# A change to a kernel

A Trainium2 kernel in raw Bass. Each change is traced through the code before it is run; then its result is given, and at the end why.

## The inputs

From the reference program:

~~~python
D_MODEL = 1024
BATCH = 1
SEQ = 256
DEPTH = 2
EPS = 1e-6
A_GROUPS = 4
A_GROUP_DIM = 128
A_CHUNK = 128
A_WIDTH = A_GROUPS * A_GROUP_DIM
B_WINDOWS = (2, 4, 8, 16)
B_GROUPS = 4
B_GROUP_DIM = 128
B_WIDTH = B_GROUPS * B_GROUP_DIM
C_HEADS = 8
C_HEAD = 64
C_WIDTH = C_HEADS * C_HEAD
C_DECAY_LORA = 64
C_AAA_LORA = 64
C_GATE_LORA = 128
C_LORA = C_DECAY_LORA + C_AAA_LORA + C_GATE_LORA
C_PROJ = 3 * C_WIDTH + C_LORA
C_GN_EPS = 64e-5
D_HEADS = 8
D_HEAD = 64
D_WIDTH = D_HEADS * D_HEAD
D_GROUPS = 2
D_STATE = 128
D_CONV = 4
D_CHUNK = 128
D_CONV_DIM = D_WIDTH + 2 * D_GROUPS * D_STATE
N_BRANCH = 4
BRANCH_WIDTH = 512
IN_SPLITS = (2 * A_WIDTH, B_WIDTH, C_PROJ, D_WIDTH, D_CONV_DIM, D_HEADS, N_BRANCH * D_MODEL)
IN_DIM = sum(IN_SPLITS)
D_FF = 3584
N_EXPERTS = 8
TOP_K = 2
N_DENSE = (DEPTH + 1) // 2
N_MOE = DEPTH // 2
kernel_name = 'hybrid_gated_4mixer_moe_trunk'
F32 = jnp.float32
~~~

The reference program's inputs, by name, type and shape:

~~~text
x: float32 [1, 256, 1024]
norm_mix_g: float32 [2, 1024]
w_in: float32 [2, 1024, 8968]
a_ln_g: float32 [2, 512]
a_ln_b: float32 [2, 512]
a_w_s: float32 [2, 4, 128, 128]
a_b_s: float32 [2, 4, 128]
b_w_pool: float32 [2, 4, 128, 128]
b_scale: float32 [2, 512]
c_mix: float32 [2, 1792]
c_w0: float32 [2, 512]
c_w2: float32 [2, 64, 512]
c_a0: float32 [2, 512]
c_a2: float32 [2, 64, 512]
c_g2: float32 [2, 128, 512]
c_k_k: float32 [2, 512]
c_k_a: float32 [2, 512]
c_r_k: float32 [2, 8, 64]
c_ln_g: float32 [2, 512]
c_ln_b: float32 [2, 512]
d_conv_w: float32 [2, 4, 1024]
d_conv_b: float32 [2, 1024]
d_dt_bias: float32 [2, 8]
d_a_log: float32 [2, 8]
d_skip: float32 [2, 8]
d_norm_g: float32 [2, 512]
w_branch: float32 [2, 4, 512, 1024]
w_out: float32 [2, 1024, 1024]
norm_ffn_g: float32 [2, 1024]
ffn_w_gate: float32 [1, 1024, 3584]
ffn_w_up: float32 [1, 1024, 3584]
ffn_w_down: float32 [1, 3584, 1024]
moe_router: float32 [1, 1024, 8]
moe_w_gate: float32 [1, 8, 1024, 3584]
moe_w_up: float32 [1, 8, 1024, 3584]
moe_w_down: float32 [1, 8, 3584, 1024]
norm_final_g: float32 [1024]
~~~

## The kernel

This version passes the check below. Parts that the changes do not touch are left out, as marked.

~~~python
from contextlib import ExitStack
import concourse.bass as bass
from concourse import mybir
F32 = mybir.dt.float32
F32R = mybir.dt.float32r
ALU = mybir.AluOpType
ACT = mybir.ActivationFunctionType
AX_X = mybir.AxisListType.X
P = 128
T = 256
D = 1024
DT = D // P
L = 2
NCH = T // P
FF = 3584
FT = FF // P
# ... lines 17 to 22 stand in the diff
CW = BLK * P
RING = 7
# ... lines 25 to 28 left out
Z_UNITS = [("zg", 0), ("zg", 1), ("xbc", 0), ("xbc", 1), ("xbc", 2), ("xbc", 3), ("v", 0), ("v", 1), ("u", 0), ("u", 1),
           ("b", 0), ("b", 1)] + [("c", i) for i in range(CT // 2)]
NZ = len(Z_UNITS)
NS = 12
MERGE_ORDER = [0, 1, 3, 2]
# ... lines 34 to 41 stand in the diff
SIDE += [("mu", 4), ("va", 4)]
N_OUT = DT // 2
N_MIX = NZ + N_MERGE + N_OUT
N_GU = FT
# ... lines 46 to 51 left out
N_CHUNKS = MOE0 + E * N_FFN
# ... lines 53 to 72 left out
    _n += _k
NSW = _n
# ... lines 75 to 96 stand in the diff
for _s in range(STEPS - 2):
    G_USES += [(("gate", _s, 0), 0), (("gate", _s, 1), 1), (("pj", _s, 0), 2), (("pj", _s, 1), 3)]
# ... lines 99 to 115 left out
def trunk(nc, x_in, stream, pp_in, cc_in, sw_in, rep_in, out):
    with ExitStack() as ctx:
# ... lines 118 to 131 left out
        small = sb("small", [P, 256])
        arena_at = -(-nc.sbuf_base // 32) * 32
        arena = sb("arena", [P, 28264])
        def part(name, at, shape):
# ... lines 136 to 143 left out
        def const(name, n=P):
            return cc[:, CC[name]:CC[name] + n]
        def par(l, name, j=0, rows=P):
            return pp[0:rows, l, PP[name] + j:PP[name] + j + 1]
        def over(ap, n):
            return ap.unsqueeze(1).to_broadcast([ap.shape[0], n, ap.shape[1]])
        def along(ap, w):
            return ap.unsqueeze(2).to_broadcast([ap.shape[0], ap.shape[1], w])
        ident, ones, heads = const("ident"), const("ones"), const("heads")
# ... lines 153 to 166 left out
        xd = tiles(17808, 2, 512)
        btok = tiles(18832, 2, P)
        xde = area(19088, 512)
        mT = tiles(19600, H, P)
        seg = tiles(20624, H, P)
        cs = tiles(21648, H, P)
        st = tiles(22672, 2, T)
# ... lines 174 to 176 left out
        ar = area(13928, 2048).rearrange("p (j c a t) -> p j c a t", j=4, c=NCH, a=2)
        nb = tiles(15976, 4)
        ka = tiles(17000, 4)
        cv = tiles(18024, 2, 512)
        kbt = tiles(19048, 2, 512)
        sc = area(20072, 4096).rearrange("p (h a t) -> p h a t", h=H, a=4)
# ... lines 183 to 185 left out
        xx = tiles(7696, H, P)
        zz = tiles(8720, H, P)
# ... lines 188 to 192 left out
        w_log, c_sum, aa, kk = (tiles(20072 + i * 1024, 4) for i in range(4))
        e_in, e_neg, e_ex = (tiles(7696 + i * 1024, 4) for i in range(3))
        k2 = tiles(24168, 4)
        tmp1 = tiles(18024, 4)
        tmp2 = tiles(19048, 4)
        sg = area(25192, 1024).rearrange("p (b f) -> p b f", b=2)
        mg = tiles(26216, DT)
        def sg_of(step, i):
            return area(4096 + 512 * i, 512) if step == STEPS - 1 else sg[:, i, :]
# ... lines 202 to 229 left out
        chunks_used = sem("chunks_used")
# ... lines 231 to 238 left out
        merged = sem("merged")
# ... lines 240 to 246 left out
        v_seq = sem("v_seq")
        a_seq = sem("a_seq")
        p_seq = sem("p_seq")
        out_stored = sem("out_stored")
        S = {n: sem(n) for n in (
# ... lines 252 to 258 stand in the diff
        flag = ctx.enter_context(nc.sbuf_tensor("flag", [P, 2], mybir.dt.int32))
        def filled(eng, l, stage):
            bank, n = M_PLAN[stage]
            eng.wait_ge(m_filled[bank], l * M_TOTAL[bank] + n)
        def m_free(eng, l, stage):
            bank, n = M_PLAN[stage]
            if l * M_TOTAL[bank] + n > 1:
                eng.wait_ge(m_drained[bank], l * M_TOTAL[bank] + n - 1)
        def m_done(eng, l, stage):
            bank, n = M_PLAN[stage]
            eng.wait_ge(m_drained[bank], l * M_TOTAL[bank] + n)
        def g_free(eng, l, unit):
            bank, n = G_PLAN[unit]
            if l * G_TOTAL[bank] + n > 1:
                eng.wait_ge(g_drained[bank], l * G_TOTAL[bank] + n - 1)
# ... lines 274 to 276 left out
        def mb(stage):
            return mbank[M_PLAN[stage][0]]
        def gb(unit):
            return gbank[G_PLAN[unit][0]]
        def chunk0(l):
            return l * MIX1
        def unit_chunk(l, unit):
            c = chunk0(l)
            if unit == ("v", 0):
                unit = ("v", 1)
# ... lines 287 to 296 left out
            def add(self, ins, s):
                ins.then_inc(s, 1)
                self.n[id(s)] = self.n.get(id(s), 0) + 1
            def step(self, ins, s=None):
                s = s or self.own
                self.add(ins, s)
                self.eng.wait_ge(s, self.n[id(s)])
# ... lines 304 to 333 left out
        def _(pe):
            pe.wait_ge(consts_in, 32)
            def mm(o, a, b, start=True, stop=True):
                return pe.matmul(o, a, b, start=start, stop=stop, skip_group_check=True)
# ... lines 338 to 341 left out
            def chunk(n):
                pe.wait_ge(landed[n % RING], 16 * (n // RING + 1))
                return ring[:, n % RING, :].rearrange("p (b m) -> p b m", b=BLK)
            def fill(l, stage, last):
                last.then_inc(m_filled[M_PLAN[stage][0]], 1)
# ... lines 347 to 357 left out
            def turn(l, stage, parts):
                m_free(pe, l, stage)
                for i, src in enumerate(parts):
                    last = pe.transpose(mb(stage)[:, i * P:(i + 1) * P], src, ident)
                fill(l, stage, last)
            def project(l, lo, hi):
                for n in range(lo, hi):
                    name, i = Z_UNITS[n]
                    slot = (chunk0(l) + n) % RING
                    if n < NS:
                        pe.wait_ge(low_ready, l * (NS + N_FFN) + n + 1)
                        low = ring_low[:, slot, :].rearrange("p (b m) -> p b m", b=BLK)
                        high = w_high[:, n % 2, :].rearrange("p (b m) -> p b m", b=BLK)
                    else:
                        w = chunk(chunk0(l) + n)
                    if name == "v":
                        if i == 0:
                            g_free(pe, l, ("v", 0))
                            g_free(pe, l, ("v", 1))
                        wl = ring_low[:, slot, :].rearrange("p (k f) -> p k f", k=4)
                        wh = w_high[:, n % 2, :].rearrange("p (k f) -> p k f", k=4)
                        for c in range(NCH):
                            for k in range(4):
                                tc = slice(c * P, (c + 1) * P)
                                last = three(gb(("v", c))[:, :], h_high[:, 4 * i + k, tc], h_low[:, 4 * i + k, tc],
                                             wh[:, k, :], wl[:, k, :], i == 0 and k == 0, i == 1 and k == 3)
                    else:
                        g_free(pe, l, (name, i))
                        for j in range(2):
                            for k in range(DT):
                                if n == 0 and j == 0 and k % 2 == 0:
                                    pe.wait_ge(S["h_split"], 8 * l + k // 2 + 1)
                                o = gb((name, i))[:, j * T:(j + 1) * T]
                                if n < NS:
                                    last = three(o, high[:, DT * j + k, :], low[:, DT * j + k, :], h_high[:, k, :], h_low[:, k, :],
                                                 k == 0, k == DT - 1)
                                else:
                                    last = mm(o, w[:, DT * j + k, :], h[:, k, :], k == 0, k == DT - 1)
                    last.then_inc(chunks_used, 1)
                    if n == 1:
                        pe.wait_ge(layer_in, 32 * (l + 1))
                        pe.wait_ge(all_consts_in, 16)
                        m_free(pe, l, "dt")
                        for k in range(DT):
                            last = mm(mb("dt")[0:H, 0:T], sw[:, SW["dt"] + H * k:SW["dt"] + H * (k + 1)], h[:, k, :],
                                      k == 0, k == DT - 1)
                        fill(l, "dt", last)
            def mixer_d_rows(l):
# ... lines 406 to 422 left out
                fill(l, "dtT", last)
                for i in range(4):
                    m_free(pe, l, f"row{i}")
                    for j in range(2):
# ... lines 427 to 452 stand in the diff
            seg4 = tiles(20840, 4)
            def mixer_a(l):
                pe.wait_ge(S["wm_ready"], l + 1)
                for c in range(NCH):
                    pe.wait_ge(S["vn_ready"], NCH * l + c + 1)
                    m_free(pe, l, f"a{c}")
                    for g in range(4):
                        last = mm(mb(f"a{c}")[:, g * P:(g + 1) * P], vtok[:, c, g * P:(g + 1) * P],
                                  sw[:, SW["w_s"] + g * P:SW["w_s"] + (g + 1) * P])
                    fill(l, f"a{c}", last)
# ... lines 463 to 465 left out
            def mixer_c(l):
                def side(point):
                    merge_quarters(l, *SIDE_AT[point])
# ... lines 469 to 476 left out
                pe.wait_ge(S["krsq"], l + 1)
                two_banks(l, "ss", lambda j: heads, lambda j: tmp1[:, j, :])
                side("bo")
                pe.wait_ge(S["rk_ready"], l + 1)
# ... lines 481 to 484 left out
                pe.wait_ge(S["ab_ready"], l + 1)
                turn(l, "kt", [ka[:, j, 0:P] for j in range(4)])
                turn(l, "nt", [nb[:, j, 0:P] for j in range(4)])
                for c in range(NCH):
                    tc = slice(c * P, (c + 1) * P)
# ... lines 490 to 506 stand in the diff
                            if v:
                                m_done(pe, l, f"x{q}{v - 1}{c}")
# ... lines 509 to 516 stand in the diff
                                last = mm(mb(f"t{q}{v}{c}")[:, i * P:(i + 1) * P], sc[:, s_, 0, :], xx[:, s_, :])
# ... lines 518 to 527 stand in the diff
                            for i in range(4):
                                s_ = 4 * q + i
                                o = mb(st_)[:, i * P:(i + 1) * P]
                                last = mm(o, zz[:, s_, :], tt[:, s_, :]) if v < LEVELS - 1 else mm(o, tt[:, s_, :], zz[:, s_, :])
# ... lines 532 to 537 left out
                    for q in range(2):
                        m_free(pe, l, f"W{q}{c}")
                        for i in range(4):
                            slot = 4 * q + i
                            hd = HEADS[slot]
# ... lines 543 to 582 left out
            def merge_quarters(l, lo, hi):
                for n in range(lo, hi):
# ... lines 585 to 593 left out
                    else:
# ... lines 595 to 607 left out
                        for k in range(4):
                            last = mm(gb(("pj", step, part // 2))[:, (part % 2) * T:(part % 2 + 1) * T], w[:, 4 * part + k, :],
                                      ys[branch][:, k, :], k == 0, k == 3)
                    if part == 3:
# ... lines 612 to 627 stand in the diff
                    if j % 2 == 0:
                        pe.wait_ge(sq_ready, 4 * n + j // 2 + 1)
                    last = mm(mb(stage)[:, 0:T], ones, sq[:, j, :], j == 0, j == DT - 1)
# ... lines 631 to 660 left out
            def expert_chunk(e, n):
                slot = (N_CHUNKS + n) % RING
# ... lines 663 to 698 left out
            def experts():
# ... lines 700 to 702 left out
                with pe.Fori(0, E) as e:
                    groups = e * GROUPS
                    for n in range(N_FFN):
# ... lines 706 to 713 left out
                        for k in range(4):
# ... lines 715 to 719 left out
                            else:
                                kt = 2 * (n - N_GU) + k // 2
# ... lines 722 to 783 left out
            rt_comb = rt[:, 0:2 * E].rearrange("p (c e) -> p c e", c=NCH)
            for l in range(L):
# ... lines 786 to 797 stand in the diff
                merge(l)
# ... lines 799 to 818 left out
        def _(act):
            q = Count(act, a_seq)
            A = nc.scalar.activation
            act.wait_ge(consts_in, 32)
            eps = cc[:, CC["eps"]:CC["eps"] + 1]
            gn_eps = cc[:, CC["gn_eps"]:CC["gn_eps"] + 1]
            def drain(l, stage, ins):
                q.add(ins, m_drained[M_PLAN[stage][0]])
# ... lines 827 to 833 left out
            def evacuate(l, units):
                for unit in units:
                    name, i = unit
                    act.wait_ge(chunks_used, unit_chunk(l, unit) + 1)
                    src = gb(unit)[:, :]
                    two = src.rearrange("p (j t) -> p j t", j=2)
                    if name == "zg":
                        ins = A(zg[:, 2 * i:2 * i + 2, :], two, ACT.Silu)
                    elif name == "xbc":
                        ins = A(xbc[:, 2 * i:2 * i + 2, 3:T + 3], two, ACT.Copy)
                    elif name == "v":
                        ins = A(vtok[:, i, :], src, ACT.Gelu_apprx_tanh)
                    elif name == "u":
                        ins = A(u[:, 2 * i:2 * i + 2, :], two, ACT.Gelu_apprx_tanh)
                    elif name == "b":
                        ins = A(zb[:, 2 * i:2 * i + 2, 16:T + 16], two, ACT.Copy)
                    else:
                        ins = A(zc[:, 2 * i:2 * i + 2, 1:T + 1], two, ACT.Copy)
                    q.add(ins, g_drained[G_PLAN[unit][0]])
            def mixer_d_dt(l):
                act.wait_ge(S["dt_raw"], l + 1)
                q.step(A(d_abs, d_raw, ACT.Abs))
                q.step(A(d_abs, d_abs, ACT.Exp, scale=-1.0))
                q.step(A(ahead[0:H, 0:1], par(l, "a_log", rows=H), ACT.Exp))
                q.step(A(d_ln, d_abs, ACT.Ln, bias=1.0), S["dt_exp"])
# ... lines 859 to 881 stand in the diff
                act.wait_ge(S["v_stats"], l + 1)
                q.add(A(small[:, 16:18], small[:, 16:18], ACT.Sqrt, bias=eps), S["v_std"])
            def mixer_b(l):
                for i in range(2):
                    filled(act, l, f"b{i}")
                    for j in range(2):
                        ins = A(yB[:, 2 * i + j, :], mb(f"b{i}")[:, j * T:(j + 1) * T], ACT.Copy, scale=par(l, "b_scale", 2 * i + j))
                        (q.add(ins, a_seq) if j == 0 else drain(l, f"b{i}", ins))
            def mixer_c(l):
                def side(first, last=None):
                    gates(l, SIDE_AT[first][0], SIDE_AT[last or first][1])
                side("cw")
# ... lines 894 to 899 stand in the diff
                        for j in range(2):
                            ins = A(dst[:, 2 * i + j, :], mb(f"{name}{i}")[:, j * T:(j + 1) * T], ACT.Sigmoid,
                                    bias=par(l, bias, 2 * i + j))
                            (q.add(ins, a_seq) if j == 0 else drain(l, f"{name}{i}", ins))
                for i in range(2):
# ... lines 905 to 912 stand in the diff
                act.wait_ge(S["cum_ready"], l + 1)
                q.add(A(e_in[:, :, :], c_sum[:, :, :], ACT.Exp), S["e_ready"])
                q.add(A(e_neg[:, :, :], c_sum[:, :, :], ACT.Exp, scale=-1.0), S["e_ready"])
                q.add(A(e_ex[:, :, :], w_log[:, :, :], ACT.Exp), S["e_ready"])
                q.add(A(small[:, 28:32], small[:, 28:32], ACT.Exp), S["e_ready"])
                act.wait_ge(S["ab_ready"], l + 1)
                m_done(act, l, "bo1")
                for c in range(NCH):
                    filled(act, l, f"vt{c}")
                    drain(l, f"vt{c}", A(cv[:, c, :], mb(f"vt{c}")[:, :], ACT.Copy))
                side("kt")
                for i, name in enumerate(("kt", "nt")):
# ... lines 925 to 938 stand in the diff
                        act.wait_ge(S["ab_ready"], l + 1)
                    else:
                        filled(act, l, "S")
                    for i in range(2):
                        drain(l, f"W{i}{c}", A(wb[:, i * T:(i + 1) * T], mb(f"W{i}{c}")[:, 0:T], ACT.Copy))
                    side(f"U{c}")
                    filled(act, l, f"U{c}")
                    drain(l, f"U{c}", A(ub, mb(f"U{c}")[:, :], ACT.Copy))
                    side(f"O{c}")
                    filled(act, l, f"O{c}")
                    drain(l, f"O{c}", A(oo[:, :, c * P:(c + 1) * P], mb(f"O{c}")[:, :].rearrange("p (j t) -> p j t", j=4), ACT.Copy))
# ... lines 950 to 957 left out
            def gates(l, lo, hi):
                for n in range(2 * STEPS):
                    step, i = n // 2, n % 2
                    if lo < 4 * MERGE_CHUNKS.index((step, i)) + 4 <= hi:
                        unit = ("gate", step, i)
# ... lines 963 to 976 left out
            def high(n, i=0):
                slot = (FFN0 + n) % RING
# ... lines 979 to 996 left out
            def experts():
                act.wait_ge(S["hg_filled"], 2)
                gathered()
                with act.Fori(0, E) as e:
                    groups = e * GROUPS
                    for n in range(N_FFN):
                        slot = (MOE0 + n) % RING
# ... lines 1004 to 1026 left out
            def overflowed(e):
                for g in range(GROUPS):
                    act.wait_ge(chunks_used, e * N_FFN + (N_CHUNKS + 4 * g + 2))
                    for i in range(2):
                        A(sil2[:, i, :], gbank[i][:, :], ACT.Silu).then_inc(silu_done, 1)
            for l in range(L):
                if l == 0:
                    act.wait_ge(x_loaded, 16)
                norm(lambda i: act.wait_ge(ffn_drained, FT + i + 1) if l else None, lambda: filled(act, l, "norm1"),
                     lambda ins: drain(l, "norm1", ins), lambda: (z_high(l, 0), z_high(l, 1)))
                split_h(2 * l)
                for n in range(10):
                    act.wait_ge(chunks_used, chunk0(l) + n + 1)
                    z_high(l, n + 2)
                    if n == 0:
                        act.wait_ge(padded, 3 * (l + 1))
                    evacuate(l, Z_UNITS[n:n + 1])
# ... lines 1044 to 1051 stand in the diff
                if l == 0:
                    m_done(act, l, "S")
# ... lines 1054 to 1059 left out
                norm(lambda i: act.wait_ge(x_mixed, N_OUT * l + i + 1), lambda: filled(act, l, "norm2"), lambda ins: drain(l, "norm2", ins),
# ... lines 1061 to 1083 left out
        def _(pool):
# ... lines 1085 to 1087 left out
            for l in range(L):
# ... lines 1089 to 1101 left out
                count = cc[:, CC["count"]:CC["count"] + 4 * T].rearrange("p (g t) -> p g t", g=4)
# ... lines 1103 to 1110 stand in the diff
        @block.vector
        def _(dve):
            q = Count(dve, v_seq)
            V = nc.vector
            TT = V.tensor_tensor
            def marker():
                return V.tensor_copy(small[:, 60:61], small[:, 61:62])
            q.step(V.memset(small[:, 60:62], 0.0))
            dve.wait_ge(consts_in, 32)
            def drain(stage, ins):
                q.add(ins, m_drained[M_PLAN[stage][0]])
# ... lines 1122 to 1136 left out
            def mixer_d_conv(l):
                for i in range(4):
                    g_done(dve, l, ("xbc", i))
                for k in range(4):
                    z_low(l, 8 + k)
                    for j in range(8):
# ... lines 1143 to 1145 left out
                        else:
                            ins = V.scalar_tensor_tensor(conv[:, j, :], xbc[:, j, k:k + T], w, conv[:, j, :], ALU.mult, ALU.add)
# ... lines 1148 to 1153 left out
            def mixer_d(l):
# ... lines 1155 to 1164 left out
                for i in range(4):
                    row = mb(f"row{i}")[:, :].rearrange("p (j t) -> p j t", j=2)
                    filled(dve, l, f"row{i}")
                    for j in range(2):
                        hd = 2 * i + j
# ... lines 1170 to 1178 left out
                q.step(V.tensor_scalar(d_end, d_end, 0.0, None, ALU.min), S["d_endraw"])
# ... lines 1180 to 1187 left out
                for c in range(NCH):
# ... lines 1189 to 1191 left out
                    if c == 0:
                        dve.wait_ge(S["er_ready"], l + 1)
# ... lines 1194 to 1197 left out
                        q.step(V.tensor_copy(seg[:, :, :], seg1[:, :, :]), S["seg_ready"])
                for c in range(NCH):
                    filled(dve, l, f"yd{c}")
                    for j in range(4):
                        ins = V.scalar_tensor_tensor(yD[:, j, c * P:(c + 1) * P], conv[:, j, c * P:(c + 1) * P], par(l, "skip", j),
                                                     mb(f"yd{c}")[:, j * P:(j + 1) * P], ALU.mult, ALU.add)
                        (q.add(ins, v_seq) if j < 3 else drain(f"yd{c}", ins))
                m_done(dve, l, "yd1")
                m_done(dve, l, "yd0")
                dve.wait_ge(v_seq, q.n[id(v_seq)])
# ... lines 1208 to 1213 stand in the diff
                    ins = V.scalar_tensor_tensor(yD[:, j, :], yD[:, j, :], par(l, "norm_d", j), rstd[:, :], ALU.mult, ALU.mult)
                    (q.add(ins, v_seq) if j == 0 else q.add(ins, S["yd_ready"]))
                dve.wait_ge(S["yd_ready"], q.n[id(S["yd_ready"])])
            def mixer_a(l):
                dve.wait_ge(layer_in, 32 * (l + 1))
                ws = sw[:, SW["w_s"]:SW["w_s"] + 512].rearrange("p (g t) -> p g t", g=4)
                q.step(TT(ws, ws, over(const("incl_up"), 4), ALU.mult), S["wm_ready"])
                for c in range(NCH):
                    g_done(dve, l, ("v", c))
                    q.step(V.bn_stats(small[:, 6 * c:6 * c + 6], vtok[:, c, :]))
                    q.step(V.bn_aggr(small[:, 12 + 20 * c:14 + 20 * c], small[:, 6 * c:6 * c + 6]))
                    q.step(V.tensor_copy(small[:, 16 + c:17 + c], small[:, 13 + 20 * c:14 + 20 * c]), S["v_stats"] if c else None)
                dve.wait_ge(S["v_std"], l + 1)
                q.step(V.reciprocal(small[:, 16:18], small[:, 16:18]))
                for c in range(NCH):
                    v = vtok[:, c, :]
# ... lines 1230 to 1235 stand in the diff
                    filled(dve, l, f"a{c}")
                    y = yA[:, :, c * P:(c + 1) * P]
                    drain(f"a{c}", TT(y, mb(f"a{c}")[:, :].rearrange("p (g t) -> p g t", g=4),
                                      rep[:, 1024:1536].rearrange("p (g t) -> p g t", g=4), ALU.add))
                    m_done(dve, l, f"a{c}")
                    q.step(TT(y, y, u[:, :, c * P:(c + 1) * P], ALU.mult), S["ya_ready"])
            def mixer_c(l):
                def side(first, last=None):
                    products(l, SIDE_AT[first][0], SIDE_AT[last or first][1])
# ... lines 1245 to 1249 left out
                for j in range(CT):
                    ins = V.scalar_tensor_tensor(zc[:, j, 1:T + 1], dif[:, j, :], par(l, "mix", j), zc[:, j, 1:T + 1], ALU.mult, ALU.add)
# ... lines 1252 to 1286 left out
                for j in range(4):
                    ins = V.scalar_tensor_tensor(tmp2[:, j, :], r[:, j, :], par(l, "r_k", j), k2[:, j, :], ALU.mult, ALU.mult)
# ... lines 1289 to 1306 left out
                for i in range(2):
                    filled(dve, l, f"bo{i}")
                    drain(f"bo{i}", TT(bv[:, 2 * i:2 * i + 2, :], mb(f"bo{i}")[:, :].rearrange("p (j t) -> p j t", j=2),
                                       v[:, 2 * i:2 * i + 2, :], ALU.mult))
                side("kt")
                mask = cc[:, CC["strict_up"]:CC["strict_up"] + 2 * P]
                for c in range(NCH):
                    for g in range(2):
                        four = slice(4 * g, 4 * g + 4)
                        filled(dve, l, f"n{g}{c}")
                        if c and g == 0:
                            filled(dve, l, "O0")
# ... lines 1319 to 1332 stand in the diff
                            four = slice(4 * g, 4 * g + 4)
                            filled(dve, l, f"t{g}{lv}{c}")
                            src = mb(f"t{g}{lv}{c}")[:, :].rearrange("p (i t) -> p i t", i=4)
                            drain(f"t{g}{lv}{c}", TT(tt[:, four, :], src, over(off, 4), ALU.mult))
                        for g in range(2):
                            four = slice(4 * g, 4 * g + 4)
# ... lines 1339 to 1344 stand in the diff
                    side(f"U{c}", f"O{c}")
                    if c == 0:
                        filled(dve, l, "S")
                        drain("S", TT(s0[:, :, :], mb("S")[:, 0:256].rearrange("p (j f) -> p j f", j=4), along(small[:, 28:32], 64), ALU.mult))
# ... lines 1349 to 1355 left out
                for i in range(2):
                    o2 = oo[:, 2 * i:2 * i + 2, :].rearrange("p j t -> p (j t)")
                    drain(f"mu{i}", V.scalar_tensor_tensor(o2, mb(f"mu{i}")[:, :], -1.0 / 64, o2, ALU.mult, ALU.add))
# ... lines 1359 to 1374 left out
            def products(l, lo, hi):
                for n in range(2 * STEPS):
                    step, i = n // 2, n % 2
                    if lo < 4 * MERGE_CHUNKS.index((step, 2)) + 4 <= hi:
                        unit = ("pj", step, i)
                        dve.wait_ge(chunks_used, unit_chunk(l, unit) + 1)
                        g_done(dve, l, ("gate", step, i))
                        if n < 4:
                            two = mg[:, 2 * n:2 * n + 2, :]
                            q.add(TT(two, gb(unit)[:, :].rearrange("p (j t) -> p j t", j=2), sg_of(step, i).rearrange("p (j t) -> p j t", j=2),
                                     ALU.mult), g_drained[G_PLAN[unit][0]])
# ... lines 1386 to 1392 stand in the diff
                    unit = ("out", i)
                    dve.wait_ge(chunks_used, unit_chunk(l, unit) + 1)
                    x2 = x[:, 2 * i:2 * i + 2, :]
                    q.add(TT(x2, gb(unit)[:, :].rearrange("p (j t) -> p j t", j=2), x2, ALU.add), g_drained[G_PLAN[unit][0]])
                    g_done(dve, l, unit)
                    q.add(marker(), x_mixed)
            def z_low(l, n):
                dve.wait_ge(high_ready, l * (NS + N_FFN) + n + 1)
                slot = (chunk0(l) + n) % RING
                TT(ring_low[:, slot, :], ring[:, slot, :], w_high[:, n % 2, :], ALU.subtract).then_inc(low_ready, 1)
            def split_h(n):
                for i in range(4):
                    dve.wait_ge(S["h_split_high"], 4 * n + i + 1)
                    two = slice(2 * i, 2 * i + 2)
                    TT(h_low[:, two, :], h[:, two, :], h_high[:, two, :], ALU.subtract).then_inc(S["h_split"], 1)
            def low(n, i=0):
                dve.wait_ge(high_ready, i * (2 * RING) + (NS + n + 1))
                slot = (FFN0 + n) % RING
# ... lines 1411 to 1431 left out
            def overflowed(e):
# ... lines 1433 to 1440 left out
                m2 = moe_tmp.rearrange("p (j t) -> p j t", j=2)
# ... lines 1442 to 1480 left out
                            V.scalar_tensor_tensor(back, prow[0:CAP, e, :], cc[0:CAP, CC["slot"]:CC["slot"] + 1], crow[0:CAP, e, :],
                                                   ALU.is_equal, ALU.mult).then_inc(S["back_ready"], 1)
# ... lines 1483 to 1542 left out
            for l in range(L):
# ... lines 1544 to 1548 left out
                    z_low(l, n)
                dve.wait_ge(all_consts_in, 16)
# ... lines 1551 to 1558 stand in the diff
                    low(0)
                norm(lambda: m_done(dve, l, "norm2"), lambda k: par(l, "norm_ffn", k), h_ready)
# ... lines 1561 to 1669 left out
~~~

## The check

Each version is built for the chip and then run in the instruction-level simulator with its race detector on. The run must end, and the outputs must be finite and agree with the reference within bounds. A version can fail by a data race, a semaphore race, a deadlock, NaN or inf, wrong values, a read of memory that it has not written, or a refusal by the build. The simulator fills memory that was never written with NaN and refuses most reads of bytes that still belong to an earlier tile.

## Change 1, to the kernel above

~~~diff
--- before.py
+++ after.py
@@ -17,6 +17,7 @@
 E = 8
 H = 8
 HEADS = [0, 2, 4, 6, 1, 3, 5, 7]
+S_ORDER = [0, 4, 1, 5, 2, 6, 3, 7]
 CT = 14
 CAP = 96
 BLK = 16
@@ -34,8 +35,9 @@
 STEPS = 8
 N_MERGE = 3 * STEPS
 MERGE_CHUNKS = [(_s, _u) for _s in range(STEPS - 2) for _u in range(3)] + [(6, 0), (6, 1), (7, 0), (7, 1), (6, 2), (7, 2)]
-SIDE = [("cw", 12), ("ss", 4), ("bo", 12), ("kt", 8)]
+SIDE = [("cw", 8), ("ss", 4), ("bo", 8), ("kt", 8)]
 for _c in range(2):
+    SIDE += [(f"s1{_c}", 1), (f"s2{_c}", 1), (f"s3{_c}", 1)]
     for _v in range(6):
         SIDE += [(f"t{_v}{_c}", 1), (f"z{_v}{_c}", 1 + (_v > 1))]
     SIDE += [(f"U{_c}", 1), (f"O{_c}", 1)]
@@ -75,22 +77,24 @@
 NREP = 3 * 512
 M_USES = ([("norm1", 0), ("dt", 1), ("cb", 2), ("xt0", 3), ("xt1", 0), ("bt", 1), ("dtT", 2)]
           + [(f"row{i}", (3 + i) % 4) for i in range(4)]
-          + [("st", 3), ("yd0", 0), ("yd1", 1), ("dn", 2), ("a0", 3), ("a1", 0), ("b0", 1), ("b1", 2)]
+          + [("st", 3), ("yd0", 0), ("yd1", 1), ("a0", 2), ("a1", 3), ("dn", 0), ("b0", 1), ("b1", 2)]
           + [("cw0", 3), ("cw1", 0), ("ca0", 1), ("ca1", 2), ("cg0", 3), ("cg1", 0), ("ss0", 1), ("ss1", 2),
              ("bo0", 3), ("bo1", 0), ("vt0", 1), ("vt1", 2), ("kt", 3), ("nt", 0)])
 for _c in range(NCH):
     _r = 2 * _c
-    M_USES += [(f"n0{_c}", (_r + 1) % 4), (f"n1{_c}", (_r + 2) % 4)] + [(f"s{_h}{_c}", (_r + 3 + _h) % 4) for _h in range(H)]
+    _r0 = _r + 1
+    M_USES += [(f"n0{_c}", (_r + 1) % 4), (f"n1{_c}", (_r + 2) % 4)] + [(f"s{_h}{_c}", (_r + 3 + _i) % 4) for _i, _h in enumerate(S_ORDER)]
+    M_USES += [(f"zi0{_c}", (_r + 3) % 4), (f"zi1{_c}", _r % 4)]
     for _v in range(LEVELS):
-        _b = _r + 6 * _v
+        _b = _r0 + 6 * _v
         if _v:
             M_USES += [(f"z0{_v - 1}{_c}", (_b - 2) % 4), (f"z1{_v - 1}{_c}", (_b - 1) % 4)]
         M_USES += [(f"t0{_v}{_c}", _b % 4), (f"t1{_v}{_c}", (_b + 1) % 4)]
         _n = "x" if _v < LEVELS - 1 else "z"
         M_USES += [(f"{_n}0{_v}{_c}", (_b + 2) % 4), (f"{_n}1{_v}{_c}", (_b + 3) % 4)]
-    M_USES += [(f"W0{_c}", (_r + 2) % 4), (f"W1{_c}", (_r + 3) % 4), (f"U{_c}", _r % 4), (f"O{_c}", (_r + 1) % 4)]
+    M_USES += [(f"W0{_c}", (_r0 + 2) % 4), (f"W1{_c}", (_r0 + 3) % 4), (f"U{_c}", _r0 % 4), (f"O{_c}", (_r0 + 1) % 4)]
     if _c == 0:
-        M_USES += [("S", 2)]
+        M_USES += [("S", (_r0 + 2) % 4)]
 M_USES += [("mu0", 1), ("mu1", 2), ("va0", 3), ("va1", 0)]
 M_USES += [("norm2", 0)]
 G_USES = [((u, i), n % 4) for n, (u, i) in enumerate(Z_UNITS)]
@@ -252,7 +256,7 @@
             "conv_done conv_silu dt_raw dt_exp cs_ready seg_ready seg_exp "
             "mt_ready d_endraw d_endexp xde_ready er_ready csc_ready yd_ready ydsq "
             "v_stats v_std vn_ready wm_ready ya_ready pooled zc_mixed lora_ready "
-            "cum_ready e_ready kr_ready krsq ss_ready ss_sqrt rk_ready ab_ready sc_ready t_ready z_ready x_ready "
+            "cum_ready e_ready kr_ready krsq ss_ready ss_sqrt rk_ready ab_ready x_ready "
             "s0_ready cent osq yc_ready gated b_done logits_top probs comb_ready crow_ready "
             "out_ready ffn_x combs_done places rows_done tok_done htok_done flag_ready put_ready back_ready "
             "hg_filled hg_high_ready hg_ready silu_tok hid_ready hid_turned eu_high_ready eu_ready y_ready zeroed back_filled back_drained h_split h_split_high gu_part").split()}
@@ -427,26 +431,36 @@
                         hd = 2 * i + j
                         last = mm(mb(f"row{i}")[:, j * T:(j + 1) * T], cc[0:H, CC["sel"] + hd * P:CC["sel"] + (hd + 1) * P], d_cs)
                     fill(l, f"row{i}", last)
-            def mixer_d_out(l):
+                    project_quarter(l, 14, i)
+            def project_quarter(l, n, part):
+                unit, half = Z_UNITS[n], part // 2
+                if part == 0:
+                    g_free(pe, l, unit)
+                w = chunk(chunk0(l) + n)
+                for k in range(4 * (part % 2), 4 * (part % 2) + 4):
+                    last = mm(gb(unit)[:, half * T:(half + 1) * T], w[:, DT * half + k, :], h[:, k, :], k == 0, k == DT - 1)
+                if part == 3:
+                    last.then_inc(chunks_used, 1)
+            def mixer_d_states(l):
                 m_done(pe, l, "bt")
                 pe.wait_ge(S["xde_ready"], l + 1)
                 m_free(pe, l, "st")
                 for g in range(2):
                     last = mm(mb("st")[:, g * T:(g + 1) * T], btok[:, g, :], xde[:, g * T:(g + 1) * T])
                 fill(l, "st", last)
-                for c in range(NCH):
-                    pe.wait_ge(S["mt_ready"], 2 * (NCH * l + c + 1))
-                    m_free(pe, l, f"yd{c}")
+            def mixer_d_out(l, c):
+                pe.wait_ge(S["mt_ready"], 2 * (NCH * l + c + 1))
+                m_free(pe, l, f"yd{c}")
+                if c:
+                    pe.wait_ge(S["csc_ready"], 2 * (l + 1))
+                    m_done(pe, l, "st")
+                for hd in range(H):
+                    q, j = 64 * (hd % 2), hd // 2
+                    o = mb(f"yd{c}")[q:q + 64, j * P:(j + 1) * P]
+                    last = mm(o, xd[:, c, hd * 64:(hd + 1) * 64], mT[:, hd, :], True, c == 0)
                     if c:
-                        pe.wait_ge(S["csc_ready"], 2 * (l + 1))
-                        m_done(pe, l, "st")
-                    for hd in range(H):
-                        q, j = 64 * (hd % 2), hd // 2
-                        o = mb(f"yd{c}")[q:q + 64, j * P:(j + 1) * P]
-                        last = mm(o, xd[:, c, hd * 64:(hd + 1) * 64], mT[:, hd, :], True, c == 0)
-                        if c:
-                            last = mm(o, st[:, hd // 4, (hd % 4) * 64:(hd % 4 + 1) * 64], cs[:, hd, :], False, True)
-                    fill(l, f"yd{c}", last)
+                        last = mm(o, st[:, hd // 4, (hd % 4) * 64:(hd % 4 + 1) * 64], cs[:, hd, :], False, True)
+                fill(l, f"yd{c}", last)
             def mixer_d_norm(l):
                 pe.wait_ge(S["ydsq"], l + 1)
                 feature_sum(l, "dn", ones, seg4, 4)
@@ -490,17 +504,28 @@
                     half = lambda hd: slice(64 * (hd % 2), 64 * (hd % 2) + 64)
                     for q in range(2):
                         m_free(pe, l, f"n{q}{c}")
-                        for i in range(4):
+                    for i in range(4):
+                        for q in range(2):
                             hd = HEADS[4 * q + i]
                             last = mm(mb(f"n{q}{c}")[:, i * P:(i + 1) * P], ar[half(hd), hd // 2, c, 0, :], nb[half(hd), hd // 2, tc])
-                        fill(l, f"n{q}{c}", last)
-                    for slot in range(H):
-                        hd, st_ = HEADS[slot], f"s{slot}{c}"
-                        m_free(pe, l, st_)
-                        both = ar[half(hd), hd // 2, c, :, :].rearrange("p a t -> p (a t)")
-                        mm(mb(st_)[:, 0:T], nb[half(hd), hd // 2, tc], both)
-                        last = mm(mb(st_)[:, T:2 * T], ka[half(hd), hd // 2, tc], both)
-                        fill(l, st_, last)
+                            if i == 3:
+                                fill(l, f"n{q}{c}", last)
+                    for p in range(4):
+                        two = S_ORDER[2 * p:2 * p + 2]
+                        for slot in two:
+                            m_free(pe, l, f"s{slot}{c}")
+                        for i, src in enumerate((nb, ka)):
+                            for slot in two:
+                                hd, st_ = HEADS[slot], f"s{slot}{c}"
+                                both = ar[half(hd), hd // 2, c, :, :].rearrange("p a t -> p (a t)")
+                                last = mm(mb(st_)[:, i * T:(i + 1) * T], src[half(hd), hd // 2, tc], both)
+                                if i:
+                                    fill(l, st_, last)
+                        if p:
+                            side(f"s{p}{c}")
+                    for q in range(2):
+                        pe.wait_ge(S["x_ready"], 2 * (NCH * l + c) + q + 1)
+                        turn(l, f"zi{q}{c}", [xx[:, 4 * q + i, :] for i in range(4)])
                     for v in range(LEVELS):
                         side(f"t{v}{c}")
                         for q in range(2):
@@ -509,8 +534,8 @@
                                 turn(l, f"z{q}{v - 1}{c}", [xx[:, 4 * q + i, :] for i in range(4)])
                         for q in range(2):
                             if v == 0:
-                                pe.wait_ge(S["x_ready"], 2 * (NCH * l + c) + q + 1)
-                                pe.wait_ge(S["sc_ready"], H * (NCH * l + c) + 4 * q + 4)
+                                for i in range(4):
+                                    m_done(pe, l, f"s{4 * q + i}{c}")
                             m_free(pe, l, f"t{q}{v}{c}")
                             for i in range(4):
                                 s_ = 4 * q + i
@@ -518,10 +543,7 @@
                             fill(l, f"t{q}{v}{c}", last)
                         side(f"z{v}{c}")
                         for q in range(2):
-                            if v == 0:
-                                pe.wait_ge(S["z_ready"], 2 * (NCH * l + c) + q + 1)
-                            else:
-                                m_done(pe, l, f"z{q}{v - 1}{c}")
+                            m_done(pe, l, f"z{q}{v - 1}{c}" if v else f"zi{q}{c}")
                             m_done(pe, l, f"t{q}{v}{c}")
                             st_ = f"x{q}{v}{c}" if v < LEVELS - 1 else f"z{q}{v}{c}"
                             m_free(pe, l, st_)
@@ -612,16 +634,18 @@
                         last.then_inc(chunks_used, 1)
             def merge(l):
                 merge_quarters(l, SIDE_END, 12 * STEPS)
-                for i in range(N_OUT):
+                for i, b in ((0, 0), (1, 0), (0, 1), (1, 1), (2, 0), (2, 1), (3, 0), (3, 1)):
                     w = chunk(chunk0(l) + NZ + N_MERGE + i)
                     if i == 0:
-                        pe.wait_ge(merged, 2 * STEPS * (l + 1))
-                    g_free(pe, l, ("out", i))
+                        pe.wait_ge(merged, 2 * STEPS * l + 14 + 2 * b)
+                    if b == 0:
+                        g_free(pe, l, ("out", i))
                     for j in range(2):
-                        for k in range(DT):
+                        for k in range(4 * b, 4 * b + 4):
                             last = mm(gb(("out", i))[:, j * T:(j + 1) * T], w[:, DT * j + k, :], mg[:, k, :],
-                                      k == 0, k == DT - 1)
-                    last.then_inc(chunks_used, 1)
+                                      k == 0 and j == 0, k == DT - 1)
+                    if b:
+                        last.then_inc(chunks_used, 1)
             def norm_sum(l, stage, n):
                 m_free(pe, l, stage)
                 for j in range(DT):
@@ -786,12 +810,14 @@
                 norm_sum(l, "norm1", 2 * l)
                 project(l, 0, 14)
                 mixer_d_rows(l)
-                project(l, 14, 16)
-                mixer_d_out(l)
+                project(l, 15, 16)
+                mixer_d_states(l)
+                mixer_d_out(l, 0)
                 project(l, 16, 17)
+                mixer_d_out(l, 1)
+                mixer_a(l)
+                project(l, 17, 18)
                 mixer_d_norm(l)
-                project(l, 17, 18)
-                mixer_a(l)
                 mixer_b(l)
                 project(l, 18, NZ)
                 mixer_c(l)
@@ -859,23 +885,26 @@
             def mixer_d(l):
                 act.wait_ge(S["conv_done"], l + 1)
                 q.add(A(conv[:, :, :], conv[:, :, :], ACT.Silu), S["conv_silu"])
+                mixer_a(l)
                 evacuate(l, Z_UNITS[12:14])
                 filled(act, l, "bt")
                 drain(l, "bt", A(btok[:, :, :], mb("bt")[:, 0:T].rearrange("p (g n) -> p g n", g=2), ACT.Copy))
-                evacuate(l, Z_UNITS[14:16])
+                q.step(A(small[:, 63:64], eps, ACT.Exp))
                 act.wait_ge(S["d_endraw"], l + 1)
                 q.step(A(d_end, d_end, ACT.Exp), S["d_endexp"])
-                for c in range(NCH):
-                    act.wait_ge(S["seg_ready"], NCH * l + c + 1)
-                    q.step(A(mT[:, :, :], seg[:, :, :], ACT.Exp), S["seg_exp"])
-                    if c == 0:
-                        filled(act, l, "st")
-                        drain(l, "st", A(st[:, :, :], mb("st")[:, :].rearrange("p (g n) -> p g n", g=2), ACT.Copy))
-                        act.wait_ge(S["csc_ready"], 2 * l + 1)
-                        q.step(A(cs[:, :, :], cs[:, :, :], ACT.Exp), S["er_ready"])
+                act.wait_ge(S["seg_ready"], NCH * l + 1)
+                q.add(A(mT[:, :, :], seg[:, :, :], ACT.Exp), S["seg_exp"])
+                act.wait_ge(S["csc_ready"], 2 * l + 1)
+                q.add(A(cs[:, :, :], cs[:, :, :], ACT.Exp), S["er_ready"])
+                evacuate(l, Z_UNITS[14:16])
+                filled(act, l, "st")
+                drain(l, "st", A(st[:, :, :], mb("st")[:, :].rearrange("p (g n) -> p g n", g=2), ACT.Copy))
+                act.wait_ge(S["seg_ready"], NCH * l + 2)
+                q.add(A(mT[:, :, :], seg[:, :, :], ACT.Exp), S["seg_exp"])
                 evacuate(l, Z_UNITS[16:17])
                 act.wait_ge(S["yd_ready"], 4 * l + 1)
                 q.add(A(tiles(20840, 4)[:, :, :], yD[:, :, :], ACT.Square), S["ydsq"])
+                evacuate(l, Z_UNITS[17:18])
                 filled(act, l, "dn")
                 drain(l, "dn", A(rms[:, :], mb("dn")[:, 0:T], ACT.Sqrt, scale=1.0 / 512, bias=eps))
             def mixer_a(l):
@@ -894,6 +923,8 @@
                 act.wait_ge(S["zc_mixed"], l + 1)
                 q.add(A(zc[0:64, 12, 1:T + 1], zc[0:64, 12, 1:T + 1], ACT.Tanh), S["lora_ready"])
                 q.add(A(zc[:, 13, 1:T + 1], zc[:, 13, 1:T + 1], ACT.Sigmoid), S["lora_ready"])
+                act.wait_ge(S["kr_ready"], l + 1)
+                q.add(A(tmp1[:, :, :], kk[:, :, :], ACT.Square), S["krsq"])
                 for name, dst, bias in (("cw", w_log, "w0"), ("ca", aa, "a0")):
                     for i in range(2):
                         filled(act, l, f"{name}{i}")
@@ -905,8 +936,6 @@
                     filled(act, l, f"cg{i}")
                     drain(l, f"cg{i}", A(gg[:, 2 * i:2 * i + 2, :], mb(f"cg{i}")[:, :].rearrange("p (j t) -> p j t", j=2), ACT.Copy))
                 side("ss")
-                act.wait_ge(S["kr_ready"], l + 1)
-                q.add(A(tmp1[:, :, :], kk[:, :, :], ACT.Square), S["krsq"])
                 act.wait_ge(S["ss_ready"], l + 1)
                 q.add(A(tmp1[:, :, :], tmp1[:, :, :], ACT.Sqrt), S["ss_sqrt"])
                 side("bo")
@@ -925,14 +954,15 @@
                     filled(act, l, name)
                     drain(l, name, A(kbt[:, i, :], mb(name)[:, :], ACT.Copy))
                 for c in range(NCH):
+                    side(f"s1{c}", f"s3{c}")
                     for v in range(LEVELS):
-                        side(f"t{v}{c}")
+                        if v:
+                            side(f"t{v}{c}")
                         for g in range(2):
-                            if v:
-                                st_ = f"z{g}{v - 1}{c}"
-                                filled(act, l, st_)
-                                drain(l, st_, A(zz[:, 4 * g:4 * g + 4, :], mb(st_)[:, :].rearrange("p (i t) -> p i t", i=4), ACT.Copy))
-                        side(f"z{v}{c}")
+                            st_ = f"z{g}{v - 1}{c}" if v else f"zi{g}{c}"
+                            filled(act, l, st_)
+                            drain(l, st_, A(zz[:, 4 * g:4 * g + 4, :], mb(st_)[:, :].rearrange("p (i t) -> p i t", i=4), ACT.Copy))
+                        side(f"z{v}{c}" if v else f"t{v}{c}", f"z{v}{c}")
                     filled(act, l, f"W0{c}")
                     filled(act, l, f"W1{c}")
                     if c == 0:
@@ -1044,8 +1074,6 @@
                 mixer_d_dt(l)
                 evacuate(l, Z_UNITS[10:12])
                 mixer_d(l)
-                mixer_a(l)
-                evacuate(l, Z_UNITS[17:18])
                 mixer_b(l)
                 evacuate(l, Z_UNITS[18:])
                 mixer_c(l)
@@ -1103,8 +1131,8 @@
                 for g, src in enumerate((p2, p4, p2, p4)):
                     q.step(G.tensor_tensor(yB[:, g, :], src[:, g, 16:w], count[:, g, :], ALU.mult))
                 q.step(G.tensor_tensor(yB[:, :, :], yB[:, :, :], zb[:, :, 16:w], ALU.subtract), S["pooled"])
-                for n in range(4, 2 * STEPS):
-                    pool.wait_ge(S["gated"], (2 * STEPS - 4) * l + n - 3)
+                for n in range(4, 12):
+                    pool.wait_ge(S["gated"], 8 * l + n - 3)
                     pool.wait_ge(merged, 2 * STEPS * l + n)
                     m2 = mg[:, 2 * (n % 4):2 * (n % 4) + 2, :]
                     G.tensor_tensor(m2, sg_of(n // 2, n % 2).rearrange("p (j t) -> p j t", j=2), m2, ALU.add).then_inc(merged, 1)
@@ -1208,6 +1236,7 @@
                 g_done(dve, l, ("zg", 0))
                 g_done(dve, l, ("zg", 1))
                 q.step(TT(yD[:, :, :], yD[:, :, :], zg[:, :, :], ALU.mult), S["yd_ready"])
+                mixer_a_out(l)
                 m_done(dve, l, "dn")
                 q.step(V.reciprocal(rstd[:, :], rms[:, :]))
                 for j in range(4):
@@ -1230,6 +1259,7 @@
                     q.step(V.tensor_scalar(v, v, small[:, 12 + 20 * c:13 + 20 * c], small[:, 16 + c:17 + c], ALU.subtract, ALU.mult))
                     q.step(TT(v, v, rep[:, 0:512], ALU.mult))
                     q.step(TT(v, v, rep[:, 512:1024], ALU.add), S["vn_ready"])
+            def mixer_a_out(l):
                 for i in range(2):
                     g_done(dve, l, ("u", i))
                 for c in range(NCH):
@@ -1319,14 +1349,11 @@
                         drain(f"n{g}{c}", TT(xx[:, four, :], mb(f"n{g}{c}")[:, :].rearrange("p (i t) -> p i t", i=4), over(const("low2"), 4), ALU.mult))
                         m_done(dve, l, f"n{g}{c}")
                         q.step(TT(xx[:, four, :], xx[:, four, :], over(ident, 4), ALU.add), S["x_ready"])
-                    for hd in range(H):
-                        filled(dve, l, f"s{hd}{c}")
-                        drain(f"s{hd}{c}", TT(sc[:, hd, :, :].rearrange("p (b a) t -> p b (a t)", b=2), mb(f"s{hd}{c}")[:, :].rearrange("p (b f) -> p b f", b=2), over(mask, 2), ALU.mult))
-                        m_done(dve, l, f"s{hd}{c}")
-                        q.step(TT(zz[:, hd, :], sc[:, hd, 0, :], const("up2"), ALU.mult), S["sc_ready"])
-                    for g in range(2):
-                        four = slice(4 * g, 4 * g + 4)
-                        q.step(TT(zz[:, four, :], zz[:, four, :], over(ident, 4), ALU.add), S["z_ready"])
+                    for slot in S_ORDER:
+                        st_ = f"s{slot}{c}"
+                        filled(dve, l, st_)
+                        drain(st_, TT(sc[:, slot, :, :].rearrange("p (b a) t -> p b (a t)", b=2), mb(st_)[:, :].rearrange("p (b f) -> p b f", b=2), over(mask, 2), ALU.mult))
+                    side(f"s1{c}", f"s3{c}")
                     for lv in range(LEVELS):
                         off = cc[:, CC["off"] + lv * P:CC["off"] + (lv + 1) * P]
                         for g in range(2):
@@ -1339,6 +1366,8 @@
                             st_, to = (f"x{g}{lv}{c}", xx) if lv < LEVELS - 1 else (f"z{g}{lv}{c}", zz)
                             if lv:
                                 m_done(dve, l, (f"x{g}{lv - 1}{c}" if lv < LEVELS - 1 else f"z{g}{lv - 1}{c}"))
+                            else:
+                                dve.wait_ge(S["x_ready"], 2 * (NCH * l + c) + 2)
                             filled(dve, l, st_)
                             drain(st_, TT(to[:, four, :], mb(st_)[:, :].rearrange("p (i t) -> p i t", i=4), to[:, four, :], ALU.add))
                         side(f"t{lv}{c}", f"z{lv}{c}")
@@ -1386,7 +1415,12 @@
                         else:
                             q.add(TT(sg_of(step, i), gb(unit)[:, :], sg_of(step, i), ALU.mult), g_drained[G_PLAN[unit][0]])
                         g_done(dve, l, unit)
-                        q.add(marker(), merged if n < 4 else S["gated"])
+                        if n < 12:
+                            q.add(marker(), merged if n < 4 else S["gated"])
+                        else:
+                            dve.wait_ge(merged, 2 * STEPS * l + n)
+                            m2 = mg[:, 2 * (n % 4):2 * (n % 4) + 2, :]
+                            q.add(TT(m2, sg_of(step, i).rearrange("p (j t) -> p j t", j=2), m2, ALU.add), merged)
             def merge(l):
                 products(l, SIDE_AT["va"][1], 12 * STEPS)
                 for i in range(N_OUT):
@@ -1551,8 +1585,8 @@
                 mixer_d_dt(l)
                 mixer_d_conv(l)
                 mixer_d_decay(l)
+                mixer_a(l)
                 mixer_d(l)
-                mixer_a(l)
                 mixer_c(l)
                 merge(l)
                 if l == 0:
~~~

### Trace

1. Hunks in order.
   - `S_ORDER` is added. SIDE loses eight quarters and gains `s1..s3` per chunk.
   - M_USES: a0/a1/dn change banks, s follows S_ORDER, `zi0/zi1` are new, later stages shift to `_r0`.
   - `sc_ready`, `t_ready`, `z_ready` leave S.
   - PE: unit 14 is projected in quarters between rows, and D output is split. n and s matmuls interleave heads. `zi` turns and `m_done` waits are new, out chunks run in two halves, and the layer order changes.
   - ACT: mixer_a moves into mixer_d, exps are regrouped with a new write to `small[:,63:64]`, krsq moves up, and `zi` drains are added.
   - Pool: n runs 4..11.
   - DVE: mixer_a is split and moved, the zz work is removed, and the last four sums move here.

2. Bank plan, D and A. Printed order is st 3, yd0 0, yd1 1, a0 2, a1 3, dn 0, b0 1, b1 2. PE runs states, out 0, out 1, `mixer_a`, `mixer_d_norm`, `mixer_b`, which is the same order. Predecessors: st after row0, yd0 after row1, yd1 after row2, a0 after row3, a1 after st, dn after yd0. ACT drains st before its second seg exp, so a1 can be freed.

3. Do the three queues stall each other in D?
   - DVE mixer_a needs evacuated v and `v_std`. ACT gives `v_std` after conv_silu, whose `conv_done` precedes DVE mixer_a. That closes.
   - PE row2 in bank 1 needs bt drained. ACT reaches it after units 12 and 13, already projected by `project(l, 0, 14)`.
   - ACT then waits `d_endraw`, first `seg_ready` and first `csc_ready`, none of which asks for st. Next come units 14 and 15: 14 increments chunks_used in part 3, and 15 comes from `project(l, 15, 16)`.
   - PE states wait `xde_ready`, which follows d_endexp. ACT unit 16 comes from `project(l, 16, 17)`, after yd0.
   - DVE reaches `mixer_a_out` after yd_ready. PE fills a0 and a1 before it waits on ydsq. No cycle appears in the printed lines.

4. Unit 14 quarters. Parts 0 and 1 take half 0 with k 0..3 and 4..7; parts 2 and 3 take half 1. Half 1's start clears the bank's bits only when half 0 is complete. `g_free` on G bank 2 waits for unit 10, which ACT drains in `evacuate(l, Z_UNITS[10:12])` before mixer_d.

5. ACT exps turned from step to add. mT is read after `seg_exp` and cs after `er_ready`, by engines that wait. The second mT exp overwrites what yd0 reads. ACT waits `seg_ready` 2, as before, and the DVE lines that would hold that back are left out, with the condition unchanged. `small[:,63:64]` lies outside marker columns 60:62, and its input is a loaded constant.

6. Bank plan, C, c=0. `_r0` is 1.
   - n0 1, n1 2; s0 3, s4 0, s1 1, s5 2, s2 3, s6 0, s3 1, s7 2; zi0 3, zi1 0; t 1,2; x 3,0.
   - v=1: z 1,2; t 3,0; x 1,2. v=5: z4 1,2; t 3,0; z5 1,2. W 3,0, U 1, O 2, S 3.
   - c=1: n 3,0, s starting at 1, zi 1,2, t 3,0. n01 follows S, which DVE drains at c=0.
   - PE takes stages in this order, and DVE drains s by `for slot in S_ORDER`.

7. Row tiles. Slots 0..3 are even heads on partitions 0-63, and 4..7 are odd heads on 64-127. The PSUM page of the Trainium skill says TensorE writes from different row tiles of one tiling mode into one bank and 32-partition quadrant at one time raise a collision. Each alternating pair uses two banks (1/2, then 3/0, then 1/2), and a reused bank passes `m_free` first. Every s half has start set, and the other half is finished, so cleared bits do no harm.

8. Is zz still the same matrix? Formerly it was sc[...,0] times up2 plus identity. n is ar0ᵀ·nb and the first s quarter is nbᵀ·ar0, its transpose. xx is n times low2 plus identity, so its transpose equals the old zz.
   - xx is ready by `x_ready`, 1 then 2 for c=0 and 3 then 4 for c=1 at l=0.
   - DVE's overwrite of xx waits for x0 to be filled, later than the turns on PE, whose matmuls complete in order.
   - ACT's write of zz at c=1 waits for zi filled, after every c=0 reader.
   - PE then waits `m_done` on zi before reading zz.

9. sc at v=0. PE waits `m_done` on s0..s3 for q=0, s4..s7 for q=1. Removing sc_ready loses no printed order. The zz work that read sc on DVE went with its waits. Whether an unprinted line still names sc_ready cannot be told.

10. Side quarters. Positions: cw 0-8, ss 8-12, bo 12-20, kt 20-28, s 28-31, t0 31-32, z0 32-33, O 48-49, c=1 s 49-52, va ends at 78. The gate chunk (4,0) completes at 52. ACT's `side(f"s1{c}", f"s3{c}")` waits for it before zi, while PE finishes it before the zi turns. The sg half it reuses had its product at 48, in side U0. At c=0, 32 completes in t0; ACT handles it after zi, already issued by PE. Branch C is first used in step 6, beyond 78.

11. Merge counts. DVE gives four merged increments, Pool eight (n 4..11), DVE four more: 16. gated is eight per layer and Pool waits 8l+1..8l+8. For n=12 DVE waits merged 12, so all Pool sums are in; n=13 waits 13, and so on. The product in sg is fenced by `g_done(dve, l, unit)` before the sum reads it. The increments are strictly ordered, so no count is met by a different one.

12. Out halves. b=0 reads mg 0..3, written last by n=12 and 13, covered by merged 14. b=1 reads 4..7 under 16. Start is only at `k == 0 and j == 0`: it clears the whole bank, so j=1, k=0 finds clear bits and overwrites. Out 1 intervening is a separate unit; the G plan for out is left out. chunks_used rises in order 0,1,2,3, and both held slots stay unreleased until b=1. The accumulation is correct.

13. krsq moved ahead of the cw drains. ACT waits kr_ready before draining cw0. Could DVE need w first? The kk computation is left out; kk itself is a key-side value squared before the aa-dependent work. tmp1 at 18024 overlaps xd and btok, read by PE for st and yd, which DVE passed earlier. Any DVE scratch use of tmp1 before ss is unseen. This stays the main residual risk.

14. Unit 17 is now evacuated before dn is drained, and yA written before dn. The positions of zc and yA are left out; the printed lines show no overlap.

15. Weighing. No printed line yields a fault. The riskiest new access is PE reading `zz` at v=0, closed by `m_done(pe, l, f"z{q}{v - 1}{c}" if v else f"zi{q}{c}")`; next is the split out accumulation, closed by the single start and merged 14/16. The leftover doubt is the early kr_ready wait. The forecast is a pass.

Verdict before the run: it passes the check (chance of passing: 77 in 100).

### Result

The version passed the check. It also gave the right result on a Trainium2 chip.

## Why change 1 passed

A near version failed with a data race:

~~~text
RaceCondition: Single-core race (core 0)
WRITE(small) without proper synchronization with prior op READ(small) which is Activation instruction #43, but this WRITE is only synchronized with Activation instructions through #42.
Prior Instruction I-7697 : ACT Activation out=[dt.float32@small_set+63:[[256, 128], [1, 1]]] in=[dt.float32@small_set+60:[[256, 128], [1, 1]], 0, 1, 0] func=ActivationFunctionType.Exp 
Current Instruction I-8994 : DVE TensorCopy wait:S[d_endraw]>=1 out=[dt.float32@small_set+60:[[256, 128], [1, 1]]] in=[dt.float32@small_set+61:[[256, 128], [1, 1]]]  update:S[seg_ready]++1
~~~

From that version to this one:

~~~diff
--- before.py
+++ after.py
@@ -847,5 +847,4 @@
             A = nc.scalar.activation
             act.wait_ge(consts_in, 32)
-            act.wait_ge(v_seq, 1)
             eps = cc[:, CC["eps"]:CC["eps"] + 1]
             gn_eps = cc[:, CC["gn_eps"]:CC["gn_eps"] + 1]
@@ -891,5 +890,5 @@
                 filled(act, l, "bt")
                 drain(l, "bt", A(btok[:, :, :], mb("bt")[:, 0:T].rearrange("p (g n) -> p g n", g=2), ACT.Copy))
-                A(small[:, 63:64], small[:, 60:61], ACT.Exp)
+                q.step(A(small[:, 63:64], eps, ACT.Exp))
                 act.wait_ge(S["d_endraw"], l + 1)
                 q.step(A(d_end, d_end, ACT.Exp), S["d_endexp"])
~~~

The version passes because each reordered hand-over keeps its guard. The easiest place to break is the added activation, `q.step(A(small[:, 63:64], eps, ACT.Exp))`. It reads `eps`, a slice of `cc` available after `act.wait_ge(consts_in, 32)`, and writes column 63. DVE's `marker()` copies column 61 to column 60, so the two share no column.

The near version read `small[:, 60:61]` instead. Its `act.wait_ge(v_seq, 1)` could order that read after the initial memset, but it held back no later DVE write. The message names the pair: Activation #43 reads column 60, and DVE's TensorCopy rewrites it while synchronised only through #42. That is an unordered write after read, as the simulator reports it. Moving the input to `eps` removes the shared bytes. `q.step` also tracks the activation, but no run separates the two edits.

The split output sum was another delicate place. `k == 0 and j == 0` leaves one start per bank. By the PSUM page, a second start at j=1 would clear the bits of the half-finished j=0 sum, and the b=1 matmuls would then overwrite it (not run).

The trace in hindsight. Step 5 decides the near fault: column 63 lies outside columns 60 and 61, and the input is a constant. Step 12 closes the split sum correctly. The recounted banks, quarters (52, 48, 32, 78) and merged counts (4 + 8 + 4 = 16) hold. Steps 5, 9, 12, 13 and 14 lean in part on left-out lines: the guard on mT, any user of `sc_ready`, the G plan of out, DVE's use of tmp1 and kk, and the places of zc and yA. The pass settles these for this build; the chip run shows the right result there. Step 15 ranks zz as riskiest and does not return to the small-column activation.

To carry over. When an otherwise unneeded activation is added, check who later rewrites its input as well as who wrote it first; a one-time wait on the first write does not protect the read from later writes. When sums sharing a PSUM bank are split and interleaved, recheck that no start falls in that bank, on the same quadrants, while another sum there is unfinished.
